# A change to a kernel

A Trainium2 kernel in raw Bass. Each change is traced through the code before it is run; then its result is given, and at the end why.

## The inputs

From the reference program:

~~~python
D_MODEL = 1024
BATCH = 1
SEQ = 1024
DEPTH = 1
GRID_W = 64
CTX_LEN = 256
N_BRANCH = 4
D_A = D_MODEL // 2
SC_K = 3
D_NA = D_MODEL // 2
NA_HEADS = 8
NA_HD = D_NA // NA_HEADS
NA_KH = 8
NA_KW = 16
D_HY = D_MODEL // 2
HY_EMB = 33
HY_FH = 64
HY_SHIFT = 0.05
HY_FAST = 0.3
HY_SLOW = 1.5
HY_TARGET = 1e-2
D_CF = D_MODEL // 2
CF_K = 31
D_FF = ((8 * D_MODEL + 3 * 256 - 1) // (3 * 256)) * 256
EPS = 1e-6
OFF_A = 0
OFF_Q = OFF_A + 3 * D_A
OFF_K = OFF_Q + D_NA
OFF_V = OFF_K + D_NA
OFF_HY = OFF_V + D_NA
OFF_CF = OFF_HY + 3 * D_HY
OFF_G = OFF_CF + 2 * D_CF
N_IN = OFF_G + N_BRANCH * D_MODEL
kernel_name = 'hybrid_conv_na_hyena_conformer_dit_block'
_drawn_inputs = setup_inputs
def setup_inputs(seed: int = 0) -> dict:
    key = jax.random.key(seed)
    k = jax.random.split(key, 34)
    L = DEPTH
    def nrm(i, shape, scale):
        return jax.random.normal(k[i], shape, jnp.float32) * scale
    return {
        'x': nrm(0, (BATCH, SEQ, D_MODEL), 1.0),
        'c': nrm(1, (BATCH, D_MODEL), 1.0),
        'ctx': nrm(2, (BATCH, CTX_LEN, D_MODEL), 1.0),
        'c_ctx': nrm(3, (D_MODEL,), 1.0),
        'w_mod': nrm(4, (L, D_MODEL, 6 * D_MODEL), 0.5 * D_MODEL ** -0.5),
        'b_mod': nrm(5, (L, 6 * D_MODEL), 0.02),
        'g_norm1': 1.0 + nrm(6, (L, D_MODEL), 0.05),
        'g_norm2': 1.0 + nrm(7, (L, D_MODEL), 0.05),
        'w_in': nrm(8, (L, D_MODEL, N_IN), D_MODEL ** -0.5),
        'conv_a': nrm(9, (L, SC_K, D_A), SC_K ** -0.5),
        'w_a_out': nrm(10, (L, D_A, D_MODEL), D_A ** -0.5),
        'q_gain': 1.0 + nrm(11, (L, NA_HD), 0.05),
        'k_gain': 1.0 + nrm(12, (L, NA_HD), 0.05),
        'rpb': nrm(13, (L, NA_HEADS, 2 * NA_KH - 1, 2 * NA_KW - 1), 0.2),
        'w_na_out': nrm(14, (L, D_NA, D_MODEL), D_NA ** -0.5),
        'conv_h': nrm(15, (L, SC_K, 3 * D_HY), SC_K ** -0.5),
        'filt_w1': nrm(16, (L, HY_EMB, HY_FH), HY_EMB ** -0.5),
        'filt_b1': nrm(17, (L, HY_FH), 0.1),
        'filt_w2': nrm(18, (L, HY_FH, HY_FH), HY_FH ** -0.5),
        'filt_b2': nrm(19, (L, HY_FH), 0.1),
        'filt_w3': nrm(20, (L, HY_FH, HY_FH), HY_FH ** -0.5),
        'filt_b3': nrm(21, (L, HY_FH), 0.1),
        'filt_w4': nrm(22, (L, HY_FH, 2 * D_HY), 0.1 * HY_FH ** -0.5),
        'filt_freq': 1.0 + nrm(23, (L, HY_FH), 0.05),
        'hy_skip': nrm(24, (L, D_HY), 0.5),
        'w_h_out': nrm(25, (L, D_HY, D_MODEL), D_HY ** -0.5),
        'conv_d': nrm(26, (L, CF_K, D_CF), CF_K ** -0.5),
        'conv_d_b': nrm(27, (L, D_CF), 0.02),
        'ln_g': 1.0 + nrm(28, (L, D_CF), 0.05),
        'ln_b': nrm(29, (L, D_CF), 0.02),
        'w_d_out': nrm(30, (L, D_CF, D_MODEL), D_CF ** -0.5),
        'w_o': nrm(31, (L, D_MODEL, D_MODEL), D_MODEL ** -0.5),
        'w_ffn_in': nrm(32, (L, D_MODEL, 2 * D_FF), D_MODEL ** -0.5),
        'w_ffn_out': nrm(33, (L, D_FF, D_MODEL), D_FF ** -0.5),
    }
def setup_inputs(seed=0):
    import zlib
    import numpy as np
    out = dict(_drawn_inputs(seed))
    spreads = {}
    factors = {'ctx': 4.807,
     'g_norm2': 3.706,
     'q_gain': 8.0,
     'k_gain': 8.0,
     'rpb': 25.032,
     'filt_freq': 7.241,
     'conv_d_b': 8.0,
     'ln_g': 8.0,
     'ln_b': 23.1}
    for name, (base, spread) in spreads.items():
        noise = np.random.default_rng([zlib.crc32(name.encode()), seed]).standard_normal(out[name].shape)
        drawn = base * np.exp(spread * noise) if base else spread * noise
        out[name] = __import__('jax').numpy.asarray(drawn.astype(out[name].dtype))
    for name, factor in factors.items():
        out[name] = (out[name] * factor).astype(out[name].dtype)
    return out
~~~

## The kernel

This version passes the check below. Parts that the changes do not touch are left out, as marked.

~~~python
from contextlib import ExitStack, contextmanager
import numpy as np
import concourse.bass as bass
from concourse import mybir
F32 = mybir.dt.float32
F32R = mybir.dt.float32r
ALU = mybir.AluOpType
ACT = mybir.ActivationFunctionType
P = 128
T = 1024
C = 256
TC = T + C
D = 1024
KT = D // P
KH = KT // 2
DB = 512
NB = DB // P
HALF = 512
# ... lines 19 to 33 left out
NBR = 4
CH = 8 * P
# ... lines 36 to 47 left out
CK_FFN = CK_WO + KT
# ... lines 49 to 51 left out
Z_A, Z_CF, Z_NA, Z_HY = range(4)
# ... lines 53 to 60 left out
M_ID, M_ONE, M_HEAD, M_REV = range(4)
# ... lines 62 to 67 left out
class Steps:
    def __init__(self, eng, sem):
        self.eng, self.sem, self.base, self.n = eng, sem, 0, 0
# ... lines 71 to 75 left out
    def done(self, ins):
        self.mark(ins)
        self.wait()
# ... lines 79 to 86 left out
def layer_program(nc, w, wmod, xc, vec, mats, checker, filt, win, gat, masks, out):
    kspec = nc.dram_tensor("kspec", (KT, P, 2, DB), F32, kind="Internal").ap()
    x0_d = nc.dram_tensor("x0_d", (NB, P, T), F32, kind="Internal").ap()
    u_d = nc.dram_tensor("u_d", (NB, P, T), F32, kind="Internal").ap()
# ... lines 91 to 95 left out
    z_d = nc.dram_tensor("z_d", (NBR, NB, P, T), F32, kind="Internal").ap()
    with ExitStack() as ctx:
        def sb(name, shape, dt=F32):
            return ctx.enter_context(nc.sbuf_tensor(name, shape, dt))
        def sem(name):
            return ctx.enter_context(nc.semaphore(name))
# ... lines 102 to 104 left out
        cs = sb("cs", [P, 2 * KT])
# ... lines 106 to 115 left out
        ident = m_sb[:, M_ID, :]
        ones = m_sb[:, M_ONE, :]
# ... lines 118 to 122 left out
        def at(name, kb, shape, dt=F32):
            size = int(np.prod(shape[1:])) * 4
            off = int(kb * KB)
            assert off + size <= room, (name, off + size, room)
            return nc.alloc_sbuf_tensor_at(name, shape, dt, offset=floor + off)
        raw = at("raw", 0, [P, 4, CH])
        whi = at("whi", 16, [P, 2, CH], F32R)
        wlo = at("wlo", 24, [P, 2, CH], F32R)
        h_hi = at("h_hi", 32, [P, KT, T], F32R)
        h_lo = at("h_lo", 64, [P, KT, T], F32R)
        c_hi = at("c_hi", 96, [P, KT, C], F32R)
        c_lo = at("c_lo", 104, [P, KT, C], F32R)
        mraw = at("mraw", 112, [P, 2, CH])
# ... lines 136 to 141 stand in the diff
        e_hi = at("e_hi", 120, [P, KT, DB], F32R)
        e_lo = at("e_lo", 136, [P, KT, DB], F32R)
        o_hi = at("o_hi", 152, [P, KT, DB], F32R)
        o_lo = at("o_lo", 168, [P, KT, DB], F32R)
        xs = at("xs", 184, [P, 2, TC])
        hx = [xs[:, 0, :], xs[:, 1, :], at("hx2", 112, [P, TC])[:, :]]
        rstd = at("rstd", 194, [P, TC])
# ... lines 149 to 153 left out
        f_h = at("f_h", 53, [64, T])
        eo = at("eo", 57, [P, 2, 2, DB])
# ... lines 156 to 161 stand in the diff
        cvo = at("cvo", 178, [P, 3, T])
        n_hi = at("n_hi", 178, [P, 2, TC], F32R)
        n_lo = at("n_lo", 188, [P, 2, TC], F32R)
        cst = at("cst", 198, [P, 4, C])
        q_t = at("q_t", 137, [P, TC])
# ... lines 167 to 173 stand in the diff
        ub = at("ub", 32, [P, NB, T])
        xu_hi = at("xu_hi", 112, [P, DB], F32R)
# ... lines 176 to 185 left out
        a_kl = at("a_kl", 178.5, [P, TC], F32R)
        a_v = at("a_v", 164.5, [P, T])
        a_vc = at("a_vc", 173.5, [P, C])
# ... lines 189 to 191 left out
        pr_hi = at("pr_hi", 32, [P, KT, DB], F32R)
        pr_lo = at("pr_lo", 48, [P, KT, DB], F32R)
# ... lines 194 to 204 stand in the diff
        y_w = at("y_w", 116, [P, 2, NB, P])
        z_hi = [at("z_hi0", 153, [P, NB, T], F32R), at("z_hi1", 32, [P, NB, T], F32R)]
# ... lines 207 to 225 left out
        ps = ctx.enter_context(nc.psum_tensor("ps", [P, 8 * HALF], F32))
        def bank(b, n=1, width=None):
            return ps[:, b * HALF:b * HALF + (width or n * HALF)]
# ... lines 229 to 236 left out
        s_mraw = [sem(f"s_mraw{i}") for i in range(2)]
        s_mused = sem("s_mused")
        s_csg = sem("s_csg")
        s_cs = sem("s_cs")
        s_xs = [sem(f"s_xs{i}") for i in range(2)]
# ... lines 242 to 247 stand in the diff
        s_w4 = sem("s_w4")
        s_eomm = sem("s_eomm")
# ... lines 250 to 287 left out
        s_lr = sem("s_lr")
        s_lf = sem("s_lf")
        s_ly = sem("s_ly")
        s_lz = sem("s_lz")
        s_zst = sem("s_zst")
        s_uld = sem("s_uld")
        s_fold = sem("s_fold")
        s_un = sem("s_un")
        s_ut = sem("s_ut")
        s_uhi = sem("s_uhi")
        s_ulo = sem("s_ulo")
# ... lines 299 to 303 left out
        s_attr = sem("s_attr")
        s_anm = sem("s_anm")
        s_aexp = sem("s_aexp")
        s_at = sem("s_at")
        s_aeva = sem("s_aeva")
        s_aevd = sem("s_aevd")
        s_apv = sem("s_apv")
# ... lines 311 to 313 left out
        s_azst = sem("s_azst")
# ... lines 315 to 320 left out
        s_x0 = sem("s_x0")
        s_id = sem("s_id")
        s_xn = sem("s_xn")
# ... lines 324 to 366 left out
        def vcol(name, i=0, n=1):
            return v_sb[:, VEC[name] + i:VEC[name] + i + n]
        block = ctx.enter_context(nc.Block())
        @block.sync
        def _(sp):
# ... lines 372 to 374 left out
            for k in range(KT):
                if k >= 2:
                    sp.wait_ge(s_ss, k - 1)
                sp.dma_start(xs[:, k % 2, :], xc[k]).then_inc(s_xs[k % 2], 16)
                for j in range(2):
                    if k >= 1:
                        sp.wait_ge(s_mused, 2 * k + j - 1)
# ... lines 382 to 396 left out
            for m in range(4):
                if m < 2:
                    sp.wait_ge(s_mused, 2 * KT)
# ... lines 400 to 415 left out
            sp.dma_start(a_m[:, :, :], masks).then_inc(s_azst, 16)
# ... lines 417 to 434 left out
            with sp.Fori(1, NB) as hp:
                sp.wait_ge(s_as, 16 * hp - 8)
                sp.wait_ge(s_attr, 16 * hp - 8)
# ... lines 438 to 440 left out
                sp.wait_ge(s_attr, 16 * hp)
                values_load(hp)
                sp.wait_ge(s_avt, hp + 1)
# ... lines 444 to 452 stand in the diff
                sp.wait_ge(s_foev, 2 * KT + d + 1)
# ... lines 454 to 456 left out
        def _(pool):
            def split(i, first=False):
                for j in range(4):
# ... lines 460 to 464 left out
                    nc.gpsimd.tensor_scalar(whi[:, j % 2, :], raw[:, j, :], 1.0, 0.0, ALU.mult,
                                            ALU.add).then_inc(s_hi, 1)
                    pool.wait_ge(s_hi, n + 1)
                    nc.gpsimd.tensor_tensor(wlo[:, j % 2, :], raw[:, j, :], whi[:, j % 2, :].bitcast(F32),
                                            ALU.subtract).then_inc(s_split, 1)
# ... lines 470 to 475 left out
        def _(pe):
# ... lines 477 to 489 left out
            def strip_parts(slot, b0, hi, lo, ks, early, sem_rest, count):
                for k0, k1 in ((0, early), (early, ks)):
                    if k0:
                        pe.wait_ge(sem_rest, count)
                    for half in range(2):
                        t = slice(half * HALF, (half + 1) * HALF)
                        for k in range(k0, k1):
                            mm = mm3(bank(b0 + half), slot, k, hi[:, k, t], lo[:, k, t], k == 0, k == ks - 1)
                return mm
            def filter_layer(n, lhsT, rhs):
                for half in range(2):
# ... lines 501 to 531 stand in the diff
            for j, t in enumerate((0, 4, 1, 5, 2, 6, 3, 7, None)):
                for part in range(2):
# ... lines 534 to 580 left out
            with pe.Fori(0, S_QKV // 2) as i:
                for j in range(2):
                    in_strip(2 * i + j, j)
                    pe.wait_ge(s_macc, 2 * i + j + 1)
                    nc.tensor.matmul(ps[:, bass.ds(6 * HALF + 4 * KT + 4 * i + 2 * j, 2)], macc[:, j, :], ones[:, 0:2],
                                     start=True, stop=True).then_inc(s_mused, 1)
# ... lines 587 to 643 left out
            def scores(hp, it):
# ... lines 645 to 647 left out
                if it:
                    pe.wait_ge(s_attr, 16 * hp + it)
# ... lines 650 to 657 left out
            def turn(hp, it):
# ... lines 659 to 667 left out
                mm.then_inc(s_at, 1)
            def values(hp, it):
# ... lines 670 to 679 left out
                mm.then_inc(s_apv, 1)
            with pe.Fori(0, NB) as hp:
# ... lines 682 to 696 left out
                for rp in range(8):
                    mm = nc.tensor.transpose(ps[:, 4 * HALF + rp * P:4 * HALF + (rp + 1) * P], a_o[:, rp, :], ident)
# ... lines 699 to 701 left out
            for half in range(2):
                for c in range(NB):
                    mm = nc.tensor.matmul(bank(4 + half), ones, cfo[:, c, half * HALF:(half + 1) * HALF],
                                          start=c == 0, stop=c == NB - 1)
            mm.then_inc(s_l1, 1)
            pe.wait_ge(s_fold, 1)
            pe.wait_ge(s_ev, KT + S_G + 2 * N_G)
            for t in range(KT + 1):
                if t >= 4:
                    pe.wait_ge(s_ulo, t - 3)
                for c in range(NB):
                    x = ub[:, c, t * P:(t + 1) * P] if t < KT else u_f[:, c, HALF:HALF + P]
                    mm = nc.tensor.transpose(bank(t % 4)[:, c * P:(c + 1) * P], x, ident)
# ... lines 715 to 738 left out
            pe.wait_ge(s_xn, 1)
# ... lines 740 to 753 left out
            def back(n):
                slot = n % 2
# ... lines 756 to 770 left out
            nc.tensor.matmul(bank(6), altr[0:1, :], xn_lo[0:1, :], start=False, stop=True).then_inc(s_y5, 1)
# ... lines 772 to 827 left out
            base, done = CK_FFN, 0
            for g, gn in enumerate(FGROUPS):
# ... lines 830 to 841 left out
                def hidden(i):
                    chunk_in(base + 2 * i)
                    pe.wait_ge(s_sil, done + i)
                    strip(0, 0, h2_hi, h2_lo).then_inc(s_used, 1)
                    chunk_in(base + 2 * i + 1)
                    pe.wait_ge(s_up, done + i)
# ... lines 848 to 854 left out
                def ffn_out(i, first=False):
                    for j in range(2):
# ... lines 857 to 859 left out
                        if first and j == 0:
                            pe.wait_ge(s_glo, done - 1)
                            strip_parts(0, 4, g_hi, g_lo, gn, gn - 1, s_glo, done).then_inc(s_used, 1)
                        else:
                            strip(j, 4 + 2 * j, g_hi, g_lo, ks=gn).then_inc(s_used, 1)
# ... lines 865 to 869 left out
        def _(act):
            own = Steps(act, s_act)
            def func(o, i, f, **kw):
                return nc.scalar.activation(o, i, f, **kw)
            def copy(o, i):
                return func(o, i, ACT.Identity)
            def rsqrt(r, sums, n):
                return func(r, sums, ACT.Abs_reciprocal_sqrt, scale=1.0 / n, bias=vcol("eps"))
            act.dma_start(v_sb[:, :], vec).then_inc(s_const, 16)
            act.dma_start(m_sb[:, :, :], mats).then_inc(s_const, 16)
# ... lines 880 to 885 stand in the diff
            for k in range(KT):
                act.wait_ge(s_xs[k % 2], 16 * (k // 2 + 1))
                func(xs[:, k % 2, :], xs[:, k % 2, :], ACT.Square).then_inc(s_sq, 1)
                if k == 2:
                    sin(0)
                if k == 4:
# ... lines 892 to 897 stand in the diff
                act.dma_start(hx[k % 3], xc[k]).then_inc(s_hx[k % 3], 16)
            act.wait_ge(s_ss, KT)
            act.wait_ge(s_mused, 2 * KT)
            for k in range(3):
                x_load(k)
            for t in range(KH):
                act.wait_ge(s_eo, t + 1)
                copy(both(e_hi, t), ab[:, t % 2, 0, :, :])
                copy(both(o_hi, t), ab[:, t % 2, 1, :, :]).then_inc(s_eohi, 1)
            act.wait_ge(s_eo, KH + 1)
            copy(xk_hi[0:1, :], eo[0:1, 0, 0, :])
            copy(xk_hi[64:65, :], eo[64:65, 0, 1, :]).then_inc(s_eohi, 1)
            def spectrum_out(q):
# ... lines 911 to 913 left out
                copy(ksp[:, :, :], bank(2 * (q % 2), 2)).then_inc(s_ev, 1)
# ... lines 915 to 919 left out
            for k in range(KT):
                act.wait_ge(s_ht, k + 1)
                func(h_hi[:, k, :], hx[k % 3][:, 0:T], ACT.Identity, bias=mod[:, k, 0:1])
                func(c_hi[:, k, :], hx[k % 3][:, T:TC], ACT.Identity, bias=mod[:, k, 1:2]).then_inc(s_hh, 1)
# ... lines 924 to 938 left out
            for g in range(2 * NB):
# ... lines 940 to 946 left out
                if g < NB:
                    act.dma_start(x0_d[g], cvo[:, 0, :]).then_inc(s_cvst, 16)
                    act.dma_start(u_d[g], cvo[:, 1, :]).then_inc(s_cvst, 16)
                else:
                    act.dma_start(z_d[Z_A, g - NB], cvo[:, 0, :]).then_inc(s_cvst, 16)
            act.wait_ge(s_kst, 16 * KT)
            act.wait_ge(s_cvst, 16 * 3 * NB)
            for t in range(N_QKV):
# ... lines 955 to 957 left out
                if t >= NB:
# ... lines 959 to 962 left out
                    copy(cst[:, u, :], bank(4 + t % 2, width=C)).then_inc(s_cev, 1)
# ... lines 964 to 993 left out
            def gate_out(hp, it):
                m, half = 8 * hp + it // 2, it % 2
                slot = it // 2 % 2
                if half:
                    act.wait_ge(s_used, CK_IN + S_G + m + 1)
                else:
                    act.wait_ge(s_gh, m + 1)
                    if it >= 4:
                        act.wait_ge(s_gst[slot], 64 * hp + 16 * (it // 4))
                func(gst[:, slot, half * HALF:(half + 1) * HALF], bank(half), ACT.Sigmoid).then_inc(s_ev, 1)
                if half:
                    act.wait_ge(s_ev, KT + S_G + 16 * hp + it + 1)
                    act.dma_start(row(gate_d, m), gst[:, slot, :]).then_inc(s_gst[slot], 16)
# ... lines 1007 to 1011 left out
            def evacuate(hp, it):
                act.wait_ge(s_at, 16 * hp + it + 1)
                if it >= 2:
                    act.wait_ge(s_apv, 16 * hp + it - 1)
                copy(a_pt[:, it % 2, 0:HALF], bank(4)).then_inc(s_aeva, 1)
            with act.Fori(0, NB) as hp:
                for it in range(16):
                    if it < 15:
                        gate_out(hp, it)
                    if it == 1:
                        act.wait_ge(s_avt, hp + 1)
                        copy(a_vt[:, :, :], bank(4, width=10 * P)).then_inc(s_avev, 1)
# ... lines 1024 to 1029 left out
                copy(a_o[:, :, :], bank(4, 2)).then_inc(s_azev, 1)
                act.wait_ge(s_azev, hp + 1)
                act.dma_start(row(z_d[Z_NA], hp), a_o.rearrange("p r c -> p (r c)")).then_inc(s_azst, 16)
                for j in range(2):
                    act.wait_ge(s_gst[j], 64 * hp + 64)
            for c in range(NB):
                act.wait_ge(s_lx, c + 1)
                func(lsq[:, c, :], cfo[:, c, :], ACT.Square).then_inc(s_lsq, 1)
            for t in range(KT):
                act.wait_ge(s_ut, t + 1)
                copy(u_hi[:, t, :], bank(t % 4)).then_inc(s_uhi, 1)
            act.wait_ge(s_ut, KT + 1)
# ... lines 1042 to 1059 stand in the diff
                copy(ps_hi[:, q, :], pw[:, q % 2, 2, :]).then_inc(s_prhi, 1)
                if q + 2 < KT:
                    act.wait_ge(s_udev, q + 1)
                    k_load(q + 2)
            def z_load(b):
                z = z_d[b].rearrange("c p t -> p c t")
                if b == Z_HY:
                    for t in (slice(0, HALF), slice(HALF + 1, T)):
                        act.dma_start(zraw[:, :, t], z[:, :, t]).then_inc(s_zld, 16)
                else:
                    act.dma_start(zraw[:, :, :], z).then_inc(s_zld, 16)
            def z_high(b):
                if b == Z_HY:
                    act.wait_ge(s_y5z, 1)
                    own.done(copy(zraw[:, :, HALF:HALF + 1], y5w.rearrange("p (c o) -> p c o", o=1)))
                act.wait_ge(s_zld, 16 * (b + 1 + (b == Z_HY)))
                copy(z_hi[b % 2][:, :, :], zraw[:, :, :]).then_inc(s_zhi, 1)
            def g_load(n):
# ... lines 1078 to 1086 stand in the diff
                act.dma_start(z_d[Z_HY].rearrange("c p t -> p c t")[:, :, t0:t0 + width],
                              y_w[:, n % 2, :, 0:width]).then_inc(s_idst[n % 2], 16)
            for i in range(KH):
                act.wait_ge(s_used, CK_IDFT + 2 * i + 2)
                if i:
                    act.wait_ge(s_yt, 2 * i)
                func(y_b[:, :], bank(2 * (i % 2) + 1), ACT.Identity, scale=1.0 / T).then_inc(s_idb, 1)
# ... lines 1094 to 1099 stand in the diff
                    y_store(2 * i - 2)
                    y_store(2 * i - 1)
            y_store(KT - 2)
            y_store(KT - 1)
            for n in range(NBR * KT):
                b, d = divmod(n, KT)
# ... lines 1106 to 1116 left out
                if b == NBR - 1:
                    act.wait_ge(s_mg, d + 1)
                    copy(m_hi[:, d, :], mrg[:, d, :]).then_inc(s_mhi, 1)
# ... lines 1120 to 1126 left out
            for half in range(2):
                t = slice(half * HALF, (half + 1) * HALF)
                act.wait_ge(s_v2, half + 1)
                rsqrt(r2[:, t], bank(4 + half), D).then_inc(s_r2, 1)
            for n in range(2 * KT):
# ... lines 1132 to 1134 left out
                func(h2_hi[:, k, t], ht[:, n % 4, :], ACT.Identity, bias=mod[:, 3 * KT + k, 0:1]).then_inc(s_h2h, 1)
            m, base = 0, CK_FFN
            for g, gn in enumerate(FGROUPS):
                for i in range(gn):
# ... lines 1139 to 1141 left out
                    func(sg[:, :], bank(0, 2), ACT.Silu).then_inc(s_sil, 1)
                    act.wait_ge(s_up, m + 1)
                    copy(g_hi[:, i, :], gm[:, :]).then_inc(s_ghi, 1)
# ... lines 1145 to 1147 left out
        def _(dve):
            own = Steps(dve, s_dve)
            tt, ts, stt = nc.vector.tensor_tensor, nc.vector.tensor_scalar, nc.vector.scalar_tensor_tensor
            def low(o, x, hi):
                return tt(o, x, hi.bitcast(F32), ALU.subtract)
# ... lines 1153 to 1162 left out
            own.done(tt(f_w4[:, 0, :], w4[:, 0:DB], w4[:, DB:2 * DB], ALU.add))
            tt(f_w4[:, 1, :], w4[:, 0:DB], w4[:, DB:2 * DB], ALU.subtract).then_inc(s_w4, 1)
            dve.wait_ge(s_const, 48)
            nc.vector.tensor_copy(altr[:, :], alt_f[:, :]).then_inc(s_alt, 1)
            own.done(ts(qg8[:, :], vcol("qg"), HD ** -0.5, None, ALU.mult))
            dve.wait_ge(s_csg, 1)
            tt(cs[:, :], csg[:, :], vcol("c", 0, 2 * KT), ALU.mult).then_inc(s_cs, 1)
            magic = float(1.5 * 2 ** 23)
# ... lines 1171 to 1176 stand in the diff
                            ALU.add, ALU.mult))
                own.done(ts(f_k[:, :], f_a[:, :], float(1 / (2 * np.pi)), magic, ALU.mult, ALU.add))
                own.done(ts(f_k[:, :], f_k[:, :], magic, None, ALU.subtract))
# ... lines 1180 to 1196 stand in the diff
            refine(rstd[:, :], nv[:, :], nt[:, :])
            dve.wait_ge(s_win, 16)
            def eo_low(t):
                dve.wait_ge(s_eohi, t + 1)
                low(both(e_lo, t), ab[:, t % 2, 0, :, :], both(e_hi, t))
                low(both(o_lo, t), ab[:, t % 2, 1, :, :], both(o_hi, t)).then_inc(s_eolo, 1)
                dve.wait_ge(s_eolo, t + 1)
            for j, t in enumerate((0, 4, 1, 5, 2, 6, 3, 7)):
                for part in range(2):
                    dve.wait_ge(s_eomm, 2 * j + part + 1)
                    tt(eo[:, j % 2, part, :], bank(4 + 2 * (j % 2) + part), win_sb[:, t, :], ALU.mult).then_inc(s_eoev, 1)
# ... lines 1208 to 1212 left out
                if j % 2:
                    tt(ab[:, t % 2, :, 0, :], eo[:, 0, :, :], eo[:, 1, :, :], ALU.add)
                    tt(ab[:, t % 2, :, 1, :], eo[:, 0, :, :], eo[:, 1, :, :], ALU.subtract).then_inc(s_eo, 1)
# ... lines 1216 to 1224 left out
            nc.vector.tensor_copy(st_m[:, 0:1], vcol("eps")).then_inc(s_eo, 1)
# ... lines 1226 to 1228 left out
            low(xk_lo[64:65, :], eo[64:65, 0, 1, :], xk_hi[64:65, :]).then_inc(s_eolo, 1)
            dve.wait_ge(s_eolo, KH + 1)
            def h_low(k):
# ... lines 1232 to 1235 left out
                low_shift(c_lo[:, k, :], hx[k % 3][:, T:TC], mod[:, k, 1:2], c_hi[:, k, :]).then_inc(s_hlo, 1)
# ... lines 1237 to 1252 left out
            def mod_part(n):
                dve.wait_ge(s_mraw[n % 2], 16 * (KT + n // 2 + 1))
                wv = mraw[:, n % 2, :].rearrange("p (k f) -> p k f", k=KT)
                by_k = cs.rearrange("p (k s) -> p k s", s=2)[:, :, 0:1].broadcast_to([P, KT, P])
                tt(mprod.rearrange("p (k f) -> p k f", k=KT), wv, by_k, ALU.mult).then_inc(s_mfree, 1)
                dve.wait_ge(s_mfree, n + 1)
                if n >= 2:
                    dve.wait_ge(s_mused, 16 + n - 1)
                nc.vector.tensor_reduce(macc[:, n % 2, :], mprod.rearrange("p (k f) -> p f k", k=KT),
                                        mybir.AxisListType.X, ALU.add).then_inc(s_macc, 1)
# ... lines 1263 to 1327 left out
            dve.wait_ge(s_azst, 16)
            own.done(nc.vector.memset(a_b[:, 0:C], 0.0))
            def tap(hp, j):
# ... lines 1331 to 1337 left out
                else:
                    stt(out=o, in0=x, scalar=wj, in1=o, op0=ALU.mult, op1=ALU.add).then_inc(s_conv, 1)
            def heads_out(hp, it):
                e, rp = divmod(it, 8)
                s = it % 2
                dve.wait_ge(s_apv, 16 * hp + it + 1)
                ts(a_o[:, rp, e * HD:(e + 1) * HD], bank(6 + s)[:, 0:HD], st_r[:, s:s + 1], None,
                   ALU.mult).then_inc(s_ao, 1)
            def weights_out(hp, it):
                s = it % 2
                dve.wait_ge(s_at, 16 * hp + it + 1)
                if it >= 2:
                    dve.wait_ge(s_apv, 16 * hp + it - 1)
                nc.vector.tensor_copy(a_pt[:, s, HALF:KEYS], bank(5, width=KEYS - HALF)).then_inc(s_aevd, 1)
                dve.wait_ge(s_aexp, 16 * hp + it + 1)
                own.mark(nc.vector.reciprocal(st_r[:, s:s + 1], st_l[:, s:s + 1]))
            with own.loop(NB, 30 + 16 + 10) as hp:
                for it in range(16):
# ... lines 1356 to 1364 left out
                    if it >= 2:
                        dve.wait_ge(s_at, 16 * hp + it - 1)
                    tap(hp, 2 * it)
                    nc.vector.tensor_tensor_reduce(a_s[:, s, :], bank(2, width=KEYS), a_b[:, :], 1.0, NEG, ALU.add,
                                                   ALU.max, st_m[:, s:s + 1]).then_inc(s_attr, 1)
                    dve.wait_ge(s_attr, 16 * hp + it + 1)
                    ts(st_nm[:, s:s + 1], st_m[:, s:s + 1], -1.0, None, ALU.mult).then_inc(s_anm, 1)
                    if it == 2:
                        dve.wait_ge(s_azst, 16 * (hp + 1))
# ... lines 1374 to 1379 left out
                        tap(hp, 2 * it + 1)
                heads_out(hp, 14)
                weights_out(hp, 15)
                own.wait()
                heads_out(hp, 15)
            dve.wait_ge(s_uld, 16)
            dve.wait_ge(s_used, CK_UDFT)
            back_u = u_f[:, :, T - 1:HALF:-1]
            nc.vector.tensor_copy(ub[:, :, 0:1], u_f[:, :, 0:1])
            nc.vector.tensor_copy(ub[:, :, HALF:HALF + 1], u_f[:, :, 0:1])
            tt(ub[:, :, 1:HALF], u_f[:, :, 1:HALF], back_u, ALU.add)
            tt(ub[:, :, HALF + 1:T], u_f[:, :, 1:HALF], back_u, ALU.subtract).then_inc(s_fold, 1)
            dve.wait_ge(s_l1, 1)
            for c in range(NB):
                stt(out=cfo[:, c, :], in0=bank(4, 2), scalar=-1.0 / DB, in1=cfo[:, c, :], op0=ALU.mult,
                    op1=ALU.add).then_inc(s_lx, 1)
            for t in range(KT):
                dve.wait_ge(s_uhi, t + 1)
                low(u_lo[:, t, :], bank(t % 4), u_hi[:, t, :]).then_inc(s_ulo, 1)
            dve.wait_ge(s_uhi, KT + 1)
            low(xu_lo[0:1, :], bank(KT % 4)[0:1, :], xu_hi[0:1, :]).then_inc(s_ulo, 1)
            dve.wait_ge(s_l2, NB)
            mean_eps(l_v[:, :], bank(6, 2), DB).then_inc(s_lf, 1)
            dve.wait_ge(s_lf, 1)
# ... lines 1404 to 1417 stand in the diff
                dve.wait_ge(s_k[s], 16 * (q // 2 + 1))
                kc, ks = k_sb[:, s, 0, :], k_sb[:, s, 1, :]
                dve.wait_ge(s_used, CK_UDFT + q + 1)
                tt(pw[:, s, 0, :], uc, kc, ALU.mult)
                tt(pw[:, s, 2, :], uc, ks, ALU.mult)
                tt(pw[:, s, 1, :], us, ks, ALU.mult)
                own.done(tt(pw[:, s, 3, :], us, kc, ALU.mult))
                tt(pw[:, s, 0, :], pw[:, s, 0, :], pw[:, s, 1, :], ALU.subtract)
                own.done(tt(pw[:, s, 2, :], pw[:, s, 2, :], pw[:, s, 3, :], ALU.add))
# ... lines 1427 to 1442 stand in the diff
            dve.wait_ge(s_x0, 16)
            def y_middle():
                dve.wait_ge(s_y5t, 1)
                mid = slice(HALF, HALF + 1)
                own.done(tt(y5w[:, :], u_f[:, :, mid].rearrange("p c o -> p (c o)"), vcol("skip", 0, NB), ALU.mult))
                own.done(tt(y5w[:, :], y5w[:, :], bank(7, width=NB), ALU.add))
                tt(y5w[:, :], y5w[:, :], x0_f[:, :, mid].rearrange("p c o -> p (c o)"), ALU.mult).then_inc(s_y5z, 1)
            def y_out(n):
                s = n % 2
                t0, width = y_range(n)
# ... lines 1453 to 1476 left out
            for n in range(NBR * KT):
# ... lines 1478 to 1484 left out
                if b == 0:
                    tt(mrg[:, d, :], bank(b0, 2), gt[:, n % 3, :], ALU.mult).then_inc(s_yev, 1)
                    dve.wait_ge(s_yev, n + 1)
                else:
                    tt(yt[:, :], bank(b0, 2), gt[:, n % 3, :], ALU.mult).then_inc(s_yev, 1)
                    dve.wait_ge(s_yev, n + 1)
                    own.done(tt(mrg[:, d, :], mrg[:, d, :], yt[:, :], ALU.add))
                if b == NBR - 1:
                    nc.vector.tensor_copy(st_m[:, 0:1], vcol("eps")).then_inc(s_mg, 1)
                    if d:
                        dve.wait_ge(s_mhi, d)
                        low(m_lo[:, d - 1, :], mrg[:, d - 1, :], m_hi[:, d - 1, :]).then_inc(s_mlo, 1)
# ... lines 1497 to 1499 left out
            low(m_lo[:, KT - 1, :], mrg[:, KT - 1, :], m_hi[:, KT - 1, :]).then_inc(s_mlo, 1)
# ... lines 1501 to 1503 left out
            for d in range(KT):
                dve.wait_ge(s_used, CK_WO + d + 1)
                stt(out=x1[:, d, :], in0=bank(2 * (d % 2), 2), scalar=mod[:, 2 * KT + d, 0:1], in1=x1[:, d, :],
                    op0=ALU.mult, op1=ALU.add).then_inc(s_woev, 1)
# ... lines 1508 to 1531 left out
            for g, gn in enumerate(FGROUPS):
                for i in range(gn):
# ... lines 1534 to 1537 left out
                    tt(gm[:, :], bank(2, 2), sg[:, :], ALU.mult).then_inc(s_up, 1)
                    dve.wait_ge(s_up, m + 1)
                    dve.wait_ge(s_ghi, m + 1)
                    low(g_lo[:, i, :], gm[:, :], g_hi[:, i, :]).then_inc(s_glo, 1)
# ... lines 1542 to 1544 left out
                for d in range(KT):
                    dve.wait_ge(s_used, base + d + 1)
                    stt(out=x1[:, d, :], in0=bank(4 + 2 * (d % 2), 2), scalar=mod[:, 5 * KT + d, 0:1],
                        in1=x1[:, d, :], op0=ALU.mult, op1=ALU.add).then_inc(s_foev, 1)
# ... lines 1549 to 1552 left out
def _chunk(wt):
    k = wt.shape[0] // P
    o = np.zeros((P, 8, P), np.float32)
    o[:, :k] = wt.reshape(k, P, P).transpose(1, 0, 2)
    return o.reshape(P, CH)
# ... lines 1558 to 1571 left out
def _chunks(w_in, w_a, w_cf, w_na, w_hy, w_o, w_fi, w_fo):
# ... lines 1573 to 1583 left out
    strips = [_chunk(w_in[:, s:s + P]) for s in starts]
    branch = [_chunk(np.concatenate([cols(b, 2 * m), cols(b, 2 * m + 1)], 0))
              for b in (w_a, w_cf, w_na, w_hy) for m in range(NB)]
    proj = [_chunk(cols(w_o, d)) for d in range(KT)]
    ffn, m = [], 0
    for gn in FGROUPS:
        for i in range(m, m + gn):
            ffn += [_chunk(cols(w_fi, i)), _chunk(cols(w_fi, FFT + i))]
# ... lines 1592 to 1597 stand in the diff
    wv = (2.0 * np.pi * np.arange(T, dtype=np.float32)[:, None] / T).astype(np.float32)
    f = np.linspace(1e-4, bands - 1, bands, dtype=np.float32)[None, :]
# ... lines 1600 to 1630 left out
def kernel(x, c, ctx, c_ctx, w_mod, b_mod, g_norm1, g_norm2, w_in, conv_a, w_a_out, q_gain, k_gain, rpb,
# ... lines 1632 to 1651 left out
    filt, win = _filter_inputs(a(filt_w1)[0], a(filt_w2)[0], a(filt_w3)[0], a(filt_w4)[0])
    gat, masks = _bias_tables(a(rpb)[0])
# ... lines 1654 to 1660 stand in the diff
    }
    nc = _bacc.Bacc("TRN2", target_bir_lowering=False, num_devices=1)
# ... lines 1663 to 1668 left out
~~~

## The check

Each version is built for the chip and then run in the instruction-level simulator with its race detector on. The run must end, and the outputs must be finite and agree with the reference within bounds. A version can fail by a data race, a semaphore race, a deadlock, NaN or inf, wrong values, a read of memory that it has not written, or a refusal by the build. The simulator fills memory that was never written with NaN and refuses most reads of bytes that still belong to an earlier tile.

## Change 1, to the kernel above

~~~diff
--- before.py
+++ after.py
@@ -136,6 +136,7 @@
         mprod = at("mprod", 199, [P, CH])
         macc = at("macc", 152, [P, 2, P])
         alt_f = at("alt_f", 96, [P, P])
+        mrow = at("mrow", 97, [2, 2, HALF])
         ab = at("ab", 96, [P, 2, 2, 2, DB])
         xk_hi = at("xk_hi", 117, [P, DB], F32R)
         xk_lo = at("xk_lo", 93.5, [P, DB], F32R)
@@ -156,6 +157,7 @@
         win_sb = at("win_sb", 65, [P, KT + 1, DB])
         nv = at("nv", 83, [P, TC])
         nt = at("nt", 88, [P, TC])
+        sqs = at("sqs", 101, [P, TC])
         cfm = at("cfm", 120, [P, NB, T + CFK - 1])
         cfo = at("cfo", 136.5, [P, NB, T])
         st = at("st", 153, [P, 6, T + 8])
@@ -167,7 +169,7 @@
         q_r = at("q_r", 142, [P, TC])
         q_v = at("q_v", 147, [P, TC])
         lsq = at("lsq", 96, [P, NB, T])
-        l_r = at("l_r", 120, [P, T])
+        l_r = at("l_r", 116, [P, T])
         l_v = at("l_v", 124, [P, T])
         l_t = at("l_t", 128, [P, T])
         u_f = at("u_f", 185, [P, NB, T])
@@ -194,11 +196,10 @@
         ps_hi = at("ps_hi", 64, [P, KT, DB], F32R)
         ps_lo = at("ps_lo", 80, [P, KT, DB], F32R)
         k_sb = at("k_sb", 96, [P, 2, 2, DB])
-        pw = at("pw", 136, [P, 2, 4, DB])
+        pw = at("pw", 120, [P, 2, 4, DB])
         x0_f = at("x0_f", 120, [P, NB, T])
         xn_hi = at("xn_hi", 108, [P, DB], F32R)
         xn_lo = at("xn_lo", 110, [P, DB], F32R)
-        xn = at("xn", 106, [P, DB])
         y_b = at("y_b", 201, [P, DB])
         y5w = at("y5w", 203, [P, NB])
         y_t = at("y_t", 112, [P, 2, DB])
@@ -242,6 +243,10 @@
         s_hx = [sem(f"s_hx{i}") for i in range(3)]
         s_sq = sem("s_sq")
         s_ss = sem("s_ss")
+        s_sum = sem("s_sum")
+        s_mrow = sem("s_mrow")
+        s_mrowc = sem("s_mrowc")
+        s_mcol = sem("s_mcol")
         s_fmm = sem("s_fmm")
         s_fred = sem("s_fred")
         s_fsin = sem("s_fsin")
@@ -444,9 +449,10 @@
                 head_in(hp, 1)
                 main_chunks(n_g + 2 * hp + 1)
             main_chunks(CK_UDFT // 4)
-            sp.wait_ge(s_azst, 16 * (NB + 1))
-            sp.wait_ge(s_apv, 16 * NB)
-            sp.dma_start(u_f[:, :, :], u_d.rearrange("c p t -> p c t")).then_inc(s_uld, 16)
+            sp.wait_ge(s_at, 16 * NB)
+            sp.wait_ge(s_attr, 16 * NB)
+            for c in range(NB):
+                sp.dma_start(u_f[:, c, :], u_d[c]).then_inc(s_uld, 16)
             with sp.Fori(CK_UDFT // 4 + 1, N_CHUNK // 4) as i:
                 main_chunks(i)
             for d in range(KT):
@@ -501,31 +507,46 @@
                     t = slice(half * HALF, (half + 1) * HALF)
                     mm = nc.tensor.matmul(bank(4 + half)[0:64, :], lhsT, rhs[:, t], start=True, stop=True)
                 mm.then_inc(s_fmm, 1)
-            def mod_tile(n, slot):
-                for k in range(KT):
-                    mm = nc.tensor.matmul(ps[:, 6 * HALF + 2 * n:6 * HALF + 2 * n + 2], mraw[:, slot, k * P:(k + 1) * P],
-                                          cs[:, 2 * k:2 * k + 2], start=k == 0, stop=k == KT - 1)
+            def mod_rows(n):
+                g, kk = divmod(n, KT // 2)
+                pe.wait_ge(s_mraw[n % 2], 16 * (n // 2 + 1))
+                for i in range(2):
+                    k = 2 * kk + i
+                    mm = nc.tensor.matmul(bank(2 + g % 2)[0:2, :], cs[:, 2 * k:2 * k + 2],
+                                          mraw[:, n % 2, i * HALF:(i + 1) * HALF], start=k == 0, stop=k == KT - 1)
                 mm.then_inc(s_mused, 1)
+                if kk == KT // 2 - 1:
+                    nc.tensor.matmul(bank(7)[0:2, 0:2], ident[0:2, 0:2], ident[0:2, 0:2],
+                                     start=True, stop=True).then_inc(s_mrow, 1)
+            def mod_columns(g):
+                pe.wait_ge(s_mrowc, g + 1)
+                for i in range(4):
+                    o = 6 * HALF + 2 * (4 * g + i)
+                    mm = nc.tensor.matmul(ps[:, o:o + 2], mrow[:, g % 2, i * P:(i + 1) * P], ident[0:2, 0:2],
+                                          start=True, stop=True)
+                mm.then_inc(s_mcol, 1)
             pe.wait_ge(s_filt, 16)
             filter_layer(0, f_sb[0:33, 2 * T:2 * T + 64], f_sb[0:33, 0:T])
             pe.wait_ge(s_const, 48)
+            pe.wait_ge(s_cs, 1)
             for k in range(KT):
-                pe.wait_ge(s_sq, k + 1)
-                for b, n in ((0, HALF), (1, HALF), (2, C)):
-                    mm = nc.tensor.matmul(bank(b, width=n), ones, xs[:, k % 2, b * HALF:b * HALF + n],
-                                          start=k == 0, stop=k == KT - 1)
-                mm.then_inc(s_ss, 1)
-                if k == 0:
-                    pe.wait_ge(s_cs, 1)
                 for j in range(2):
-                    pe.wait_ge(s_mraw[j], 16 * (k + 1))
-                    mod_tile(2 * k + j, j)
+                    mod_rows(2 * k + j)
+                if k in (2, 4, 6):
+                    mod_columns(k // 2 - 1)
                 if k == 2:
                     pe.wait_ge(s_fsin, 1)
                     filter_layer(1, f_sb[:, 2 * T + 64:2 * T + 128], f_h)
                 if k == 4:
                     pe.wait_ge(s_fsin, 2)
                     filter_layer(2, f_sb[:, 2 * T + 128:2 * T + 192], f_h)
+            pe.wait_ge(s_ss, KT)
+            for b, n in ((0, HALF), (1, HALF), (2, C)):
+                if b == 2:
+                    pe.wait_ge(s_mrowc, KT // 2)
+                mm = nc.tensor.matmul(bank(b, width=n), ones, sqs[:, b * HALF:b * HALF + n], start=True, stop=True)
+            mm.then_inc(s_sum, 1)
+            mod_columns(KT // 2 - 1)
             pe.wait_ge(s_fsin, 3)
             pe.wait_ge(s_w4, 1)
             pe.wait_ge(s_mod1, 1)
@@ -880,6 +901,11 @@
             act.dma_start(alt_f[:, :], checker).then_inc(s_const, 16)
             act.wait_ge(s_const, 48)
             func(csg[:, :], vcol("c", 0, 2 * KT), ACT.Sigmoid).then_inc(s_csg, 1)
+            def row_out(g):
+                act.wait_ge(s_mrow, g + 1)
+                if g >= 2:
+                    act.wait_ge(s_mcol, g - 1)
+                copy(mrow[:, g % 2, :], bank(2 + g % 2)[0:2, :]).then_inc(s_mrowc, 1)
             def sin(n):
                 act.wait_ge(s_fred, n + 1)
                 func(f_h[:, :], f_a[:, :], ACT.Sin).then_inc(s_fsin, 1)
@@ -892,6 +918,9 @@
                     sin(1)
                 if k == 6:
                     sin(2)
+                if k in (2, 4, 6):
+                    row_out(k // 2 - 1)
+            row_out(KT // 2 - 1)
             act.wait_ge(s_nv, 1)
             rsqrt(rstd[:, :], bank(0, width=TC), D).then_inc(s_r0, 1)
             def x_load(k):
@@ -1042,18 +1071,11 @@
             copy(xu_hi[0:1, :], bank(KT % 4)[0:1, :]).then_inc(s_uhi, 1)
             act.wait_ge(s_lf, 1)
             rsqrt(l_r[:, :], bank(6, 2), DB).then_inc(s_lr, 1)
-            for c in range(NB):
-                act.wait_ge(s_ly, c + 1)
-                func(cfo[:, c, :], cfo[:, c, :], ACT.Silu, scale=vcol("lng", c),
-                     bias=vcol("lnb", c)).then_inc(s_lz, 1)
-                act.wait_ge(s_lz, c + 1)
-                act.dma_start(z_d[Z_CF, c], cfo[:, c, :]).then_inc(s_zst, 16)
             def k_load(q):
                 act.dma_start(k_sb[:, q % 2, :, :], kspec[q]).then_inc(s_k[q % 2], 16)
             act.wait_ge(s_l2, NB)
             k_load(0)
             k_load(1)
-            act.dma_start(x0_f[:, :, :], x0_d.rearrange("c p t -> p c t")).then_inc(s_x0, 16)
             for q in range(KT):
                 act.wait_ge(s_pr, q + 1)
                 copy(pr_hi[:, q, :], pw[:, q % 2, 0, :])
@@ -1078,9 +1100,15 @@
                 b, d = divmod(n, KT)
                 act.dma_start(gt[:, n % 3, :], gate_d[GATE_OF[b] * KT + d]).then_inc(s_gld[n % 3], 16)
             act.wait_ge(s_prlo, KT)
-            z_load(0)
+            act.dma_start(x0_f[:, :, :], x0_d.rearrange("c p t -> p c t")).then_inc(s_x0, 16)
             for n in range(3):
                 g_load(n)
+            for c in range(NB):
+                act.wait_ge(s_ly, c + 1)
+                func(cfo[:, c, :], cfo[:, c, :], ACT.Silu, scale=vcol("lng", c),
+                     bias=vcol("lnb", c)).then_inc(s_lz, 1)
+                act.wait_ge(s_lz, c + 1)
+                act.dma_start(z_d[Z_CF, c], cfo[:, c, :]).then_inc(s_zst, 16)
             def y_store(n):
                 act.wait_ge(s_idz, n + 1)
                 t0, width = y_range(n)
@@ -1094,6 +1122,8 @@
                 if i == 0:
                     act.wait_ge(s_y5, 1)
                     func(y_t[0:1, 1, :], bank(6)[0:1, :], ACT.Identity, scale=1.0 / T).then_inc(s_y5c, 1)
+                    act.wait_ge(s_zst, 16 * NB)
+                    z_load(0)
                 if i == 1:
                     z_high(0)
                 if i:
@@ -1171,6 +1201,13 @@
             p1 = 6.28125
             p2 = float(np.float32(np.round((2 * np.pi - p1) * 2 ** 21) / 2 ** 21))
             p3 = float(np.float32(2 * np.pi - p1 - p2))
+            def add_squares(k):
+                dve.wait_ge(s_sq, k + 1)
+                if k == 0:
+                    nc.vector.tensor_copy(sqs[:, :], xs[:, 0, :]).then_inc(s_ss, 1)
+                else:
+                    tt(sqs[:, :], sqs[:, :], xs[:, k % 2, :], ALU.add).then_inc(s_ss, 1)
+                dve.wait_ge(s_ss, k + 1)
             for n in range(3):
                 dve.wait_ge(s_fmm, n + 1)
                 own.done(ts(f_a[:, :], bank(4, 2)[0:64, :], vcol("fb", n)[0:64, :], vcol("freq")[0:64, :],
@@ -1180,17 +1217,19 @@
                 for part in (p1, p2, p3):
                     own.done(stt(out=f_a[:, :], in0=f_k[:, :], scalar=-part, in1=f_a[:, :], op0=ALU.mult, op1=ALU.add))
                 ts(f_a[:, :], f_a[:, :], 3.1415925, -3.1415925, ALU.min, ALU.max).then_inc(s_fred, 1)
+                for k in ((0, 1, 2), (3, 4), (5, 6, 7))[n]:
+                    add_squares(k)
             def mod_out(a, b):
                 for s in range(2):
                     ins = tt(mod[:, a:b, s], ps[:, 6 * HALF + 2 * a + s:6 * HALF + 2 * b:2], vcol("bmod", a, b - a), ALU.add)
                 return ins
-            dve.wait_ge(s_mused, 2 * KT)
+            dve.wait_ge(s_mcol, KT // 2)
             mod_out(0, 2 * KT).then_inc(s_mod1, 1)
             dve.wait_ge(s_mod1, 1)
             for s in range(2):
                 own.done(stt(out=aff[:, :, s], in0=mod[:, KT:2 * KT, s], scalar=1.0, in1=vcol("g1", 0, KT),
                              op0=ALU.add, op1=ALU.mult))
-            dve.wait_ge(s_ss, KT)
+            dve.wait_ge(s_sum, 1)
             mean_eps(nv[:, :], bank(0, width=TC), D).then_inc(s_nv, 1)
             dve.wait_ge(s_nv, 1)
             dve.wait_ge(s_r0, 1)
@@ -1404,14 +1443,11 @@
             dve.wait_ge(s_lr, 1)
             dve.wait_ge(s_lx, NB)
             refine(l_r[:, :], l_v[:, :], l_t[:, :])
-            for c in range(NB):
-                tt(cfo[:, c, :], cfo[:, c, :], l_r[:, :], ALU.mult).then_inc(s_ly, 1)
             def pr_low(q):
                 dve.wait_ge(s_prhi, q + 1)
                 low(pr_lo[:, q, :], pw[:, q % 2, 0, :], pr_hi[:, q, :])
                 low(ps_lo[:, q, :], pw[:, q % 2, 2, :], ps_hi[:, q, :]).then_inc(s_prlo, 1)
                 dve.wait_ge(s_prlo, q + 1)
-            dve.wait_ge(s_zst, 16 * NB)
             for q in range(KT):
                 s = q % 2
                 uc, us = bank(2 * s), bank(2 * s + 1)
@@ -1427,16 +1463,18 @@
                 if q == 0:
                     own.done(ts(pw[0:1, s, 0, :], pw[0:1, s, 0, :], 0.5, None, ALU.mult))
                     dve.wait_ge(s_un, 1)
-                    own.done(tt(xn[0:1, :], bank(4)[0:1, :], ks[0:1, :], ALU.mult))
-                    own.done(ts(xn[0:1, :], xn[0:1, :], 0.5, None, ALU.mult))
-                    own.done(nc.vector.tensor_copy(xn_hi[0:1, :], xn[0:1, :]))
-                    low(xn_lo[0:1, :], xn[0:1, :], xn_hi[0:1, :]).then_inc(s_xn, 1)
+                    own.done(tt(pw[0:1, s, 1, :], bank(4)[0:1, :], ks[0:1, :], ALU.mult))
+                    own.done(ts(pw[0:1, s, 1, :], pw[0:1, s, 1, :], 0.5, None, ALU.mult))
+                    own.done(nc.vector.tensor_copy(xn_hi[0:1, :], pw[0:1, s, 1, :]))
+                    low(xn_lo[0:1, :], pw[0:1, s, 1, :], xn_hi[0:1, :]).then_inc(s_xn, 1)
                 nc.vector.tensor_copy(st_m[:, 0:1], vcol("eps")).then_inc(s_udev, 1)
                 nc.vector.tensor_copy(st_m[:, 1:2], vcol("eps")).then_inc(s_pr, 1)
                 dve.wait_ge(s_pr, q + 1)
                 if q:
                     pr_low(q - 1)
             pr_low(KT - 1)
+            for c in range(NB):
+                tt(cfo[:, c, :], cfo[:, c, :], l_r[:, :], ALU.mult).then_inc(s_ly, 1)
             def z_low(b):
                 dve.wait_ge(s_zhi, b + 1)
                 low(z_lo[b % 2][:, :, :], zraw[:, :, :], z_hi[b % 2][:, :, :]).then_inc(s_zlo, 1)
@@ -1592,6 +1630,10 @@
         ffn += [_chunk(w_fo[m * P:(m + gn) * P, d * P:(d + 1) * P]) for d in range(KT)]
         m += gn
     return np.stack(spectrum + strips + spectrum + inverse + branch + proj + ffn)
+def _modulation(w):
+    rows = [w[kk * 2 * P:(kk + 1) * 2 * P, g * HALF:(g + 1) * HALF].reshape(2, P, HALF).transpose(1, 0, 2)
+            .reshape(P, CH) for g in range(2 * D // HALF) for kk in range(KT // 2)]
+    return np.stack(rows + [_chunk(w[:, j * P:(j + 1) * P]) for j in range(2 * KT, 6 * KT)])
 def _filter_inputs(w1, w2, w3, w4):
     bands = 16
     t = np.linspace(0.0, 1.0, T, dtype=np.float32)[:, None]
@@ -1654,7 +1696,7 @@
     arrays = {
         "w": _chunks(a(w_in)[0], a(w_a_out)[0], a(w_d_out)[0], a(w_na_out)[0], a(w_h_out)[0], a(w_o)[0],
                      a(w_ffn_in)[0], a(w_ffn_out)[0]),
-        "wmod": np.stack([_chunk(a(w_mod)[0][:, j * P:(j + 1) * P]) for j in range(6 * KT)]),
+        "wmod": _modulation(a(w_mod)[0]),
         "xc": np.ascontiguousarray(np.concatenate([a(x)[0], a(ctx)[0]], 0).T.reshape(KT, P, TC)),
         "vec": np.ascontiguousarray(vec), "mats": mats,
         "checker": np.outer(sign, sign), "filt": filt, "win": win, "gat": gat, "masks": masks,
~~~

### Trace

1. Hunks in order.
   - `mrow` is added at 97 KiB and `sqs` at 101.
   - `l_r` moves from 120 to 116, `pw` from 136 to 120, and `xn` is removed.
   - Semaphores `s_sum`, `s_mrow`, `s_mrowc` and `s_mcol` are added.
   - SP: the `u_f` load waits on `s_at` and `s_attr` and becomes four DMAs, one per `c`.
   - PE: modulation is computed as rows in banks 2 and 3, then turned into bank 6. The norm sums become one pass over `sqs`.
   - ACT: `row_out` is added. The Silu and Z_CF store move behind the spectrum loop, as does `x0_f`, and `z_load(0)` moves into the `KH` loop at `i == 0`.
   - DVE: `add_squares` is added, and the waits move to `s_mcol` and `s_sum`. The `cfo` multiply moves and the `s_zst` wait goes. The xn work uses `pw[0:1, s, 1, :]`.
   - Host: `_modulation` repacks `wmod`.

2. Space. `mrow` is 2*512*4 = 4096 bytes per partition, 97 to 101. `alt_f` is 512 bytes, 96 to 96.5. `sqs` is 1280*4 = 5 KiB, 101 to 106. `ab` covers 96 to 112, but DVE writes it only after `s_sum` and after `s_eomm`. PE signals `s_eomm` behind its last reads of `sqs` and `mrow`. There is no overlap in time among the printed buffers.

3. Does the row packing match? Chunk n = 4g+kk holds rows 256kk to 256kk+255 and columns 512g to 512g+511, with half i at `i * HALF`. PE uses `k = 2 * kk + i` with `cs[:, 2k:2k+2]`, giving [2, 512]. n=0 starts at k=0, n=3 ends at k=7, n=15 ends g=3. Chunks 16 and up are still `_chunk` of j = 16..47, so the later `mod_part` reads the layout it had.

4. Turning the rows. lhsT is `mrow[:, g % 2, i*P:(i+1)*P]`, [2, 128], and rhs is `ident[0:2, 0:2]`, so the output is [128, 2] at `6 * HALF + 2*(4g+i)`. That is the column pair `mod_out` reads. Each matmul has `start=True`. The Trainium skill's PSUM page says this clears bits and not data, and nothing in bank 6 accumulates, so earlier columns survive.

5. Banks 2 and 3. Group 2 first writes bank 2 at n=8 (k=4). `mod_columns(0)` at k=2 already waited `s_mrowc` 1. Group 3 writes bank 3 at n=12 (k=6), after `mod_columns(1)` waited for 2. The sum into bank 2 waits `s_mrowc` 4. For `mrow` slots, `row_out(2)` waits `s_mcol` 1 and `row_out(3)` waits 2. The dummy matmul into bank 7 follows the group, and matmuls complete in program order, so `s_mrow` covers the whole row.

6. Can this interlock?
   - SP k=2 needs `s_ss` 1 from `add_squares(0)`, which DVE runs after layer 0's reduction, needing `s_fmm` 1 and `s_sq` 1.
   - ACT k=2 does the Square, `sin(0)`, then `row_out(0)`, which needs n=3 done.
   - PE k=2 then runs `mod_columns(0)` and filter layer 1, and DVE n=1 adds squares 3 and 4.
   - SP k=5 needs `s_ss` 4, which follows.
   - SP k=7 needs 6, from `add_squares(5)` behind `s_fmm` 3. PE issues that at k=4 after `row_out(1)` at ACT k=4, whose `xs` load needed only `s_ss` 3.
   - ACT k=6 needs `sin(2)`, then `row_out(2)` with n=11 done. PE k=6 follows.

   The order closes without a cycle.

7. `xs` reuse. DVE now reads each slot and increments `s_ss`, and SP waits `k - 1` before refilling. `x_load` waits `s_ss` KT and `s_mused` 16, covering `xs` and the `mraw` bytes under `hx2`. `sqs` is first written by the k=0 copy, and each add is followed by a wait on its own `s_ss`.

8. The `u_f` load. SP now issues:
   `for c in range(NB): sp.dma_start(u_f[:, c, :], u_d[c]).then_inc(s_uld, 16)`
   The total is 64. What does the reader wait for? DVE still has `dve.wait_ge(s_uld, 16)`, untouched, then `dve.wait_ge(s_used, CK_UDFT)`. It then reads `u_f[:, :, 0:1]`, `u_f[:, :, 1:HALF]` and `back_u`, all four values of c.

9. Does anything else cover the other 48? `s_used` counts PE strips. The strips up to CK_UDFT do not read `u_f`, and no printed PE wait before them is on `s_uld`. SP's following `main_chunks` calls are issued, not waited, behind these DMAs, and the DMA page says completion is not FIFO per issuing engine. The strips up to CK_UDFT use chunks that SP loaded before these DMAs, so they do not prove that `u_f` landed. The page also states that with several DMAs in flight on one semaphore the count can be filled by another's engines. Value 16 may thus come from c=0, from c=3 or from pieces of all four. No single increment is fixed for this wait, and planes c=1..3 are unordered with the fold. This is a fault on every schedule in terms of ordering. Whether bytes are actually stale depends on timing.

10. The old waits on `s_azst` and `s_apv` are gone. After `s_at` 64 and `s_attr` 64 the score and bias tiles have been consumed, but the bytes under 185 to 201 KiB are allocated in left-out lines. This stays open and is not counted.

11. `pw` at 120 to 136. `l_v` (124) and `l_t` (128) are used on DVE before the first `pw` write, and `cfo` starts at 136.5, so the dropped `s_zst` wait is no longer needed. `x0_f` over the same bytes is loaded after `act.wait_ge(s_prlo, KT)`, when DVE's lows are done and ACT's own copies lie behind `s_prhi`. `l_r` at 116 to 120 shares bytes with `y_w`, both ordered on DVE with `cfo` done first.

12. xn in `pw[0:1, 0, 1, :]`. The subtraction that read slot 1 is followed by an `own.done` on a later DVE instruction. ACT reads only indices 0 and 2. `ks` stays valid until `s_udev`, which comes after.

13. The moved Silu block needs `s_ly`, which DVE gives after `pr_low(KT - 1)`, before any wait on ACT's later steps. `z_load(0)` waits `s_zst` 64 and `z_high(0)` comes at i=1, so nothing interlocks in the printed lines. `gt` and `zraw` addresses are left out.

14. Weighing: the modulation and norm rewrite closes. The one firm fault is the stale threshold of 16 against four increments of 16. It is met first as a wait that any of four unordered DMA completions can satisfy. The data race on `u_f` planes 1 to 3 is the same fault one instruction later. The forecast is a semaphore race, with a data race as the near alternative.

Verdict before the run: it fails with a semaphore race (chance of passing: 4 in 100).

### Result

The version read memory that it had not written, or went out of bounds.

~~~text
RuntimeError: Attempt to read data for sbuf tensor u_f_96 (id: 67) accessed memory that's potentially conflicting with
  - a_g1_115 (line 127, 
~~~

## Trying a fix

Steps 8 and 9 found it: `dve.wait_ge(s_uld, 16)` stands before the fold although four loads raise `s_uld` to 64. The message's `u_f_96` is the tensor the fold reads; unlanded bytes still belong to `a_g1_115`. The message is cut after "line 127".

~~~diff
--- before.py
+++ after.py
@@ -1422,5 +1422,5 @@
                 own.wait()
                 heads_out(hp, 15)
-            dve.wait_ge(s_uld, 16)
+            dve.wait_ge(s_uld, 16 * NB)
             dve.wait_ge(s_used, CK_UDFT)
             back_u = u_f[:, :, T - 1:HALF:-1]
~~~

`16 * NB` is 64, the sum of all four loads' increments, so all planes have landed before the fold, and PE's later transpose stands behind `s_fold`. SP needs nothing from the fold to issue the loads, so no cycle arises. The risk left is a hidden second fault: the dropped `s_azst` and `s_apv` waits, or the moved `pw` and `l_r` against tiles in left-out lines. A pass is the likelier outcome. Chance of passing: 85 in 100.

The patched version failed with a data race.

~~~text
RaceCondition: Single-core race (core 0)
WRITE(xu_lo_99) without proper synchronization with prior op READ(a_o_104) that updates s_azst to 80, but this WRITE only waited on s_azst >= 64. The prior op is SDMA packets on HWDGE queue of Activation (qActDynamicHW) engines 0,1,2,3,4,5,6,7,8,9,10,11,12,13,14,15 (#90 on engine 0).
Prior Instruction I-6039 : ACT DMACopy out=[dt.float32@z_d_set:R[Activation_tmp_6037][[1024, 128], [1, 1024]], R64[Activation_bcreg1_lo:Activation_bcreg1_hi]] in=[dt.float32@a_o_104_set:[[1024, 128], [1, 1024]], R64[Activation_bcreg1_lo:Activation_bcreg1_hi]] queue=qActDynamicHW mode=Copy oob_is_err=True cce_op=AluOpType.bypass single_packet=False ant_dge_precooked=True  update:S[s_azst]+=16
[cut]
~~~

### A second try, on top of the first

The first fault is gone: the fold ran and a fault behind it shows. ACT's last store of `a_o` to `z_d[Z_NA]` raises `s_azst` to 80, that is 16 for `masks` and 16 for each of NB stores. DVE's write of `xu_lo` shares bytes with `a_o`, yet DVE has waited only for 64, at `it == 2` of the last round. The change removed SP's `s_azst` wait for `16 * (NB + 1)` before the `u_f` load; through `s_uld` it had also ordered this write. A wait for 80 must come back ahead of the write. Before the fold it also covers later writes, `l_r` at its new 116 included, through `s_fold` and `s_lf`, and leaves the loads early. The dropped `s_apv` wait needs no twin: `heads_out(hp, 15)` waits for 64.

~~~diff
--- before.py
+++ after.py
@@ -1423,4 +1423,5 @@
                 heads_out(hp, 15)
             dve.wait_ge(s_uld, 16 * NB)
+            dve.wait_ge(s_azst, 16 * (NB + 1))
             dve.wait_ge(s_used, CK_UDFT)
             back_u = u_f[:, :, T - 1:HALF:-1]
~~~

At 80 every store has read `a_o`, so the `xu_lo` write is ordered. ACT issues the last store after `s_azev`, which needs only DVE's `heads_out(hp, 15)`, already past, so the wait closes no cycle. What remains is a further fault behind this one: `pw` at 120, the moved Silu block or `z_load(0)` against tiles whose addresses are left out. That risk is modest against a likely pass. Chance of passing: 83 in 100.

The patched version passed the check.

The run confirms both waits together, 64 on `s_uld` and 80 on `s_azst`; the patched version was not run on a chip. It cures both faults but over-orders: the first patched run reported no race at the fold, so the fold need not follow the last `a_o` store. The addresses of `a_o` and `xu_lo` are left out, so that they share bytes rests on the message. "which needs only DVE's `heads_out(hp, 15)`" is false: ACT's `copy(a_o[:, :, :], bank(4, 2))` also needs PE's transposes.

## Why change 1 failed

The rule for the loads comes from the Trainium skill's DMA page: an intermediate count does not tell which bytes have landed. In the passing kernel one DMA filled the whole tensor, so 16 was the full count. By that page a chip could also fold stale bytes and return wrong values. That was not run.

The second fault has its own rule. An engine's write over bytes that a DMA still reads must be ordered after that DMA's completion. Before the change SP waited for `16 * (NB + 1)` on `s_azst` before it issued the `u_f` load. DVE's wait on `s_uld` carried that order to the fold and to all DVE work behind it. With SP's wait gone, nothing put the last store's completion before DVE's write of `xu_lo`.

The trace in hindsight. Steps 8 and 9 found the real lines and the right count, 16 against 64. The error is in step 14, which turned the finding into "a semaphore race, with a data race as the near alternative". It assumed without checking that the ambiguous wait would be reported before its effect. Steps 9 and 14 also name only planes 1 to 3 as unordered; plane 0 is just as unordered, since the 16 can come from another load or from pieces of all four.

The printed check says the simulator "refuses most reads of bytes that still belong to an earlier tile". With some planes not yet loaded, a read across all values of `c` can meet exactly that refusal. The trace never asked what the unlanded bytes held.

Step 10 left the removed `s_azst` and `s_apv` waits open, looking only at the bytes of `u_f`, and did not count them. It did not ask which later writes had relied on them through `s_uld`. The second run showed one on DVE, so "The one firm fault" in step 14 was one too few.

To carry over. When one DMA is split into several on the same semaphore, recount every wait on it: wait for the full total, or give each separately consumed part its own semaphore. If the destination reuses an earlier tile's bytes, the simulator may report the early read as a read of that tile's data. When a wait is removed, follow the semaphores behind it to every later access that relied on it.
